# A change to a kernel

A Trainium2 kernel in Tile for eight cores. Each change is traced through the code before it is run; then its result is given, and at the end why.

## The inputs

From the reference program:

~~~python
D_MODEL = 1024
BATCH = 1
SEQ = 1024
DEPTH = 1
N_META = 16
CHUNK = 128
PAD = CHUNK - N_META
RET_HEADS = 4
RET_QK_DIM = 128
RET_V_DIM = 256
SWA_Q_HEADS = 16
SWA_KV_HEADS = 4
SWA_GROUP = SWA_Q_HEADS // SWA_KV_HEADS
SWA_HEAD_DIM = 64
SWA_WINDOW = 128
D_FF = 4 * D_MODEL
EPS = 1e-6
RET_QK_W = RET_HEADS * RET_QK_DIM
RET_V_W = RET_HEADS * RET_V_DIM
SWA_Q_W = SWA_Q_HEADS * SWA_HEAD_DIM
SWA_KV_W = SWA_KV_HEADS * SWA_HEAD_DIM
IN_SPLITS = (RET_QK_W, RET_QK_W, RET_V_W, RET_V_W, SWA_Q_W, SWA_KV_W, SWA_KV_W, D_MODEL, D_MODEL)
D_IN = 2 * RET_QK_W + 2 * RET_V_W + SWA_Q_W + 2 * SWA_KV_W + 2 * D_MODEL
kernel_name = 'hybrid_retention_swa_block'
_drawn_inputs = setup_float32
def setup_float32(seed: int = 0) -> dict:
    key = jax.random.key(0)
    ks = jax.random.split(key, 16)
    f = jnp.float32
    nrm = lambda k, shape, scale: jax.random.normal(k, shape, f) * scale
    return {
        'x': nrm(ks[0], (BATCH, SEQ, D_MODEL), 1.0),
        'meta_tokens': nrm(ks[1], (N_META, D_MODEL), 1.0),
        'mix_norm_g': 1.0 + nrm(ks[2], (DEPTH, D_MODEL), 0.02),
        'w_in': nrm(ks[3], (DEPTH, D_MODEL, D_IN), D_MODEL ** -0.5),
        'ret_norm_g': 1.0 + nrm(ks[4], (DEPTH, RET_HEADS, RET_V_DIM), 0.02),
        'q_norm_g': 1.0 + nrm(ks[5], (DEPTH, SWA_HEAD_DIM), 0.02),
        'k_norm_g': 1.0 + nrm(ks[6], (DEPTH, SWA_HEAD_DIM), 0.02),
        'sinks': nrm(ks[7], (DEPTH, SWA_Q_HEADS), 0.5),
        'w_ret_branch': nrm(ks[8], (DEPTH, RET_V_W, D_MODEL), RET_V_W ** -0.5),
        'w_swa_branch': nrm(ks[9], (DEPTH, SWA_Q_W, D_MODEL), SWA_Q_W ** -0.5),
        'w_out': nrm(ks[10], (DEPTH, D_MODEL, D_MODEL), D_MODEL ** -0.5),
        'mlp_norm_g': 1.0 + nrm(ks[11], (DEPTH, D_MODEL), 0.02),
        'w_up': nrm(ks[12], (DEPTH, D_MODEL, D_FF), D_MODEL ** -0.5),
        'w_down': nrm(ks[13], (DEPTH, D_FF, D_MODEL), D_FF ** -0.5),
    }
def setup_float32(seed=0):
    import zlib
    import numpy as np
    out = dict(_drawn_inputs(seed))
    spreads = {}
    factors = {'mix_norm_g': 3.69,
     'ret_norm_g': 8.0,
     'q_norm_g': 8.0,
     'k_norm_g': 8.0,
     'sinks': 8.0,
     'mlp_norm_g': 3.228}
    for name, (base, spread) in spreads.items():
        noise = np.random.default_rng([zlib.crc32(name.encode()), seed]).standard_normal(out[name].shape)
        drawn = base * np.exp(spread * noise) if base else spread * noise
        out[name] = __import__('jax').numpy.asarray(drawn.astype(out[name].dtype))
    for name, factor in factors.items():
        out[name] = (out[name] * factor).astype(out[name].dtype)
    return out
def setup_inputs():
    return {k: jnp.asarray(v).astype(jnp.bfloat16) for k, v in setup_float32(0).items()}
~~~

## The kernel

This version passes the check below. Parts that the changes do not touch are left out, as marked.

~~~python
import numpy as np
import ml_dtypes
import concourse.bass as bass
from concourse import mybir
F32 = mybir.dt.float32
BF = mybir.dt.bfloat16
ACTF = mybir.ActivationFunctionType
ALU = mybir.AluOpType
AX = mybir.AxisListType
D = 1024
EPS = 1e-6
RING = 12
GROUPS = [list(range(8))]
T0 = 504
C_VDEC, C_ODEC, C_FLAG, C_NSLOPE, C_HALO, C_MB = 0, 5, 9, 10, 14, 16
NC_TAB = C_MB + 256
def input_shard_spec():
    return {}
def _tables():
    tab = np.zeros((8, 128, NC_TAB), np.float64)
    i = np.arange(128)
    for c in range(8):
        p, j = c // 2, c % 2
        lg = np.log1p(-(2.0 ** (-5.0 - p)))
        for b in range(4):
            t = j * 512 + b * 128 + i
            tab[c, :, C_VDEC + b] = np.exp(-lg * (t - T0)) * 128.0**-0.5
            tab[c, :, C_ODEC + b] = 256 * EPS * np.exp(-2 * lg * (t - T0))
        if j == 0:
            tab[c, :16, C_VDEC + 4] = np.exp(-lg * (i[:16] - 16 - T0)) * 128.0**-0.5
        tab[c, :, C_FLAG] = j
        slopes = 2.0 ** (-8.0 * np.arange(1, 17) / 16)
        tab[c, :, C_NSLOPE : C_NSLOPE + 4] = -slopes[p * 4 : p * 4 + 4][None]
        tab[c, :, C_HALO] = -1e30 if j == 0 else 0.0
        mb = tab[c, :, C_MB:].reshape(128, 4, 4, 16)
# ... lines 36 to 50 left out
    return tab.astype(np.float32), dm.astype(np.float32), cb.astype(bf)
def kernel(tc, ins, outs):
# ... lines 53 to 66 left out
    with (
        tc.sbuf_pool(name="const", bufs=1) as cp,
        tc.sbuf_pool(name="work", bufs=2) as wp,
        tc.psum_pool(name="mm", bufs=3) as pm,
        tc.psum_pool(name="qk", bufs=2) as pq,
        tc.psum_pool(name="tr", bufs=2) as pt,
        tc.psum_pool(name="st", bufs=1) as ps,
    ):
# ... lines 75 to 77 left out
        def ring(nm):
            return wp.tile([128, 8, 512], BF, name=nm, tag="ring", bufs=RING)
        cb = cp.tile([128, 258], BF, name="cb")
        nc.sync.dma_start(out=cb[:], in_=cb_d[:, :])
        ident = cb[:, 0:128]
# ... lines 83 to 85 left out
        xt = [cp.tile([16 if t == 5 else 128, D], BF, name=f"xt{t}", tag=f"x{t}") for t in range(7)]
        def ldx(t, row):
            nc.sync.dma_start(out=xt[t][:], in_=x[bass.ds(row, 128), :])
# ... lines 89 to 91 left out
        nc.scalar.dma_start(out=xt[5][:], in_=meta[:, :])
# ... lines 93 to 99 left out
        wq = ring("wq")
        nc.sync.dma_start(out=wq[:, :, 128:384], in_=w_in[:, :, bass.ds(sp4 * 256 + 3072, 256)])
        nc.sync.dma_start(out=wq[:, :, 0:128], in_=w_in[:, :, bass.ds(sp4 * 128, 128)])
        wrg = ring("wrg")
        nc.sync.dma_start(out=wrg[:, :, 0:256], in_=w_in[:, :, bass.ds(sp4 * 256 + 2048, 256)])
        wgt = ring("wgt")
        for n in range(2):
            nc.sync.dma_start(
                out=wgt[:, :, n * 256 : n * 256 + 256], in_=w_in[:, :, bass.ds(sp4 * 256 + 4608 + n * 1024, 256)]
            )
        gpid = nc.gpsimd.partition_id()
        gp4 = gpid // 2
        tab = cp.tile([128, NC_TAB], F32, name="tab")
        nc.gpsimd.dma_start(out=tab[:], in_=tab_d[bass.ds(gpid, 1), :, :].rearrange("o p c -> p (o c)"))
        negh = cp.tile([128, 4], F32, name="negh")
        nc.gpsimd.memset(negh[:], -0.5)
        dist = cp.tile([128, 256], F32, name="dist")
        nc.gpsimd.dma_start(out=dist[:], in_=dm_d[:, :])
        sink_b = cp.tile([128, 4], BF, name="sink_b")
        nc.gpsimd.dma_start(out=sink_b[:], in_=ins["sinks"][0:1, bass.ds(gp4 * 4, 4)].to_broadcast([128, 4]))
        vec2 = cp.tile([12, 128], BF, name="vec2")
        nc.gpsimd.dma_start(out=vec2[0:8, :], in_=ins["mlp_norm_g"][0].rearrange("(k p) -> k p", p=128))
        nc.gpsimd.dma_start(out=vec2[8:10, :], in_=ins["ret_norm_g"][0, bass.ds(gp4, 1), :].rearrange("o (k p) -> (o k) p", p=128))
        for r, nm in ((10, "q_norm_g"), (11, "k_norm_g")):
            nc.gpsimd.dma_start(
                out=vec2[r : r + 1, :].rearrange("a (h d) -> a h d", h=2),
                in_=ins[nm][0:1, :].unsqueeze(1).to_broadcast([1, 2, 64]),
            )
        nc.gpsimd.dma_start(out=xt[6][0:64, :], in_=x[bass.ds(gpid * 64, 64), :])
        nc.gpsimd.dma_start(out=xt[6][64:128, :], in_=x[bass.ds(gpid * 64 + 512, 64), :])
        bulk = []
        def wpiece(nm, src):
            w = ring(nm)
            d = nc.sync.dma_start(out=w[:], in_=src)
            if len(bulk) >= 2:
                tc.add_manual_dep(
                    d.ins,
                    bulk[-2].ins.name,
                    mybir.DependencyInfo(mybir.DependencyClass.Sync, mybir.DependencyReason.DATA),
                    reason="bulk loads stay two deep",
                )
            bulk.append(d)
            return w
        half = lambda w, n: w[:, :, n * 512 : n * 512 + 512]
        wb = [[wpiece(f"w{b}{n}", half(w, n)) for n in range(2)] for b, w in (("r", w_r), ("s", w_s))]
        wo = [wpiece(f"wo{n}", half(w_o, n)) for n in range(2)]
        wu = [wpiece(f"wu{n}", half(w_u, n)) for n in range(8)]
        wd = [wpiece(f"wd{n}", w_d[:, (n % 4) * 8 : (n % 4) * 8 + 8, (n // 4) * 512 : (n // 4) * 512 + 512]) for n in range(8)]
        kT = cp.tile([128, 2, 656], BF, name="kT")
        nc.vector.memset(kT[:], 0.0)
        vmeta = cp.tile([128, 4, 64], BF, name="vmeta")
        nc.vector.memset(vmeta[:], 0.0)
        onesf = cp.tile([128, 128], F32, name="onesf")
        nc.vector.memset(onesf[:], 1.0)
        onesb = cp.tile([128, 1], BF, name="onesb")
        nc.vector.memset(onesb[:], 1.0)
        gm = cp.tile([128, 8], F32, name="gm")
        gv = cp.tile([128, 12], F32, name="gv")
        g_mix, g_mlp, g_ret = gm[:], gv[:, 0:8], gv[:, 8:10]
        xg = cp.tile([128, 8, 656], BF, name="xg", tag="xgt")
        xoT = cp.tile([128, 8, 128], BF, name="xoT")
        F7 = lambda nm: cp.tile([128, 7], F32, name=nm)
        ss, mse, rs, rs2, vsc, e64, eo, rsh, rs8 = (
            F7(n) for n in ("ss", "mse", "rs", "rs2", "vsc", "e64", "eo", "rsh", "rs8")
        )
        rows = lambda t: slice(0, 16 if t == 5 else 128)
        toks = lambda t: slice(t * 128, t * 128 + (16 if t == 5 else 128))
        def vec_cols(dst, src, n):
            vec_ps = pt.tile([128, n], BF, name="tr", tag="tr")
            nc.tensor.transpose(vec_ps[:], src[:], ident[0:n, 0:n])
            nc.vector.tensor_copy(dst, vec_ps[:])
        def rms_pow(o, a, e, n):
            nc.gpsimd.tensor_scalar(o, a, e, None, ALU.add)
            nc.gpsimd.tensor_tensor(o, o, n, ALU.pow)
        def prep(t):
            p, n = rows(t), rows(t).stop
            tp = pt.tile([128, 8, 128], BF, name="tr", tag="tr")
            for k in range(8):
                nc.tensor.transpose(tp[:, k, 0:n], xt[t][:, k * 128 : k * 128 + 128], ident[p, p])
            if t == 6:
# ... lines 180 to 194 stand in the diff
                nc.vector.reciprocal(rs2[p, c], mse[p, c])
            nc.vector.tensor_scalar(e64[p, c], mse[p, c], 64 * EPS, None, ALU.mult)
            if t != 4:
                vt = 4 if t == 5 else t
                nc.vector.tensor_tensor(vsc[p, c], rs2[p, c], tab[p, C_VDEC + vt : C_VDEC + vt + 1], ALU.mult)
        ktok, vtil, vsw, kn = {}, {}, {}, {}
        ssk = F7("ssk")
        rkn = F7("rkn")
# ... lines 203 to 217 stand in the diff
                ktok[t] = cp.tile([p.stop, 128], BF, name=f"ktok{t}")
                nc.scalar.copy(ktok[t][:], kp[p, 0:128])
                vtil[t] = cp.tile([p.stop, 256], BF, name=f"vtil{t}")
                nc.vector.tensor_scalar(vtil[t][:], kp[p, 128:384], vsc[p, c], None, ALU.mult)
            rms_pow(rkn[p, c], ssk[p, c], e64[p, c], negh[p, 0:1])
        def kv2(t):
            p, c = rows(t), slice(t, t + 1)
            kp = kps[t]
            vsw[t] = cp.tile([p.stop, 64], BF, name=f"vsw{t}")
            nc.vector.tensor_scalar(vsw[t][:], kp[p, 448:512], rs[p, c], None, ALU.mult)
            kn[t] = cp.tile([p.stop, 2, 64], BF, name=f"kn{t}")
            nc.vector.tensor_scalar(
                kn[t][:], kp[p, 384:448].unsqueeze(1).to_broadcast([p.stop, 2, 64]), rkn[p, c], None, ALU.mult
            )
        def s_update(t, n):
            nc.tensor.matmul(s_ps[:], lhsT=ktok[t][:], rhs=vtil[t][:], start=n == 0, stop=True, skip_group_check=True)
            nc.scalar.copy(s_loc[n][:], s_ps[:])
        gqk = cp.tile([128, 1], F32, name="gqk")
        sink = cp.tile([128, 4], F32, name="sink")
        bias = cp.tile([128, 4, 3, 128], F32, name="bias", tag="bias")
        def scales():
            nc.vector.tensor_scalar(rsh[:, 0:4], rs[:, 0:4], 0.5, None, ALU.mult)
            nc.vector.tensor_scalar(rs8[:, 0:4], rs[:, 0:4], 8.0, None, ALU.mult)
            nc.vector.tensor_tensor(eo[:, 0:4], mse[:, 0:4], tab[:, C_ODEC : C_ODEC + 4], ALU.mult)
            nc.vector.scalar_tensor_tensor(gqk[:], gv[:, 10:11], 8.0, gv[:, 11:12], ALU.mult, ALU.mult)
            nc.vector.tensor_copy(sink[:], sink_b[:])
        def biases():
            for h in range(4):
                nc.vector.tensor_scalar(
                    bias[:, h, 1:3, :],
                    dist[:].rearrange("p (a c) -> p a c", a=2),
                    tab[:, C_NSLOPE + h : C_NSLOPE + h + 1],
                    None,
                    ALU.mult,
                )
            nc.vector.tensor_scalar(bias[:, :, 0, :], bias[:, :, 1, :], tab[:, C_HALO : C_HALO + 1], None, ALU.add)
        qn, sqT, qps, rqs = {}, {}, {}, {}
        def qs(b):
            qp = pq.tile([128, 256], F32, name="qk", tag="qk") if b < 2 else pm.tile([128, 256], F32, name="mm", tag="mm")
            qps[b] = qp
            for k in range(8):
                nc.tensor.matmul(
                    qp[:], lhsT=xg[:, k, toks(b)], rhs=wq[:, k, 128:384], start=k == 0, stop=k == 7
                )
            sqj = wp.tile([128, 256], F32, name="sqj", tag="sqj")
            nc.scalar.activation(sqj[:], qp[:], ACTF.Square)
            ssq = wp.tile([128, 4], F32, name="ssq", tag="ssq")
            nc.vector.reduce_sum(ssq[:], sqj[:].rearrange("p (h d) -> p h d", h=4), axis=AX.X)
            rq = wp.tile([128, 4], F32, name="rq", tag="rq")
            rms_pow(rq[:], ssq[:], e64[:, b : b + 1], negh[:])
            rqs[b] = rq
        def qnorm(b):
            qn[b] = wp.tile([128, 4, 64], BF, name="qn", tag="qn")
            nc.vector.tensor_tensor(
                qn[b][:],
                qps[b][:].rearrange("p (h d) -> p h d", h=4),
                rqs[b][:].unsqueeze(2).to_broadcast([128, 4, 64]),
                ALU.mult,
            )
        def qt(b):
            tp = pt.tile([128, 2, 128], BF, name="tr", tag="tr")
            for f in range(2):
                nc.tensor.transpose(tp[:, f, :], qn[b][:].rearrange("p h d -> p (h d)")[:, f * 128 : f * 128 + 128], ident)
            sqT[b] = cp.tile([128, 2, 128], BF, name=f"sqT{b}")
            nc.scalar.copy(sqT[b][:], tp[:])
        def ktr():
            ktp = pt.tile([128, 656], BF, name="tr", tag="tr")
            for n, t in enumerate((4, 0, 1, 2, 3, 5)):
                m = rows(t).stop
# ... lines 287 to 376 stand in the diff
        scT = cp.tile([128, 4, 128], BF, name="scT")
        sg, yr_ = {}, {}
        s_in = cp.tile([128, 256], BF, name="s_in")
# ... lines 380 to 390 stand in the diff
                nc.tensor.transpose(krp[:, b * 128 : b * 128 + 128], ktok[b][:], ident)
            nc.scalar.copy(rkT[:], krp[:])
        def rscore():
            scp = pm.tile([128, 4, 128], F32, name="mm", tag="mm")
            for b in range(4):
# ... lines 396 to 411 stand in the diff
            nc.tensor.matmul(op[:], lhsT=rqT[:, s], rhs=s_in[:], start=False, stop=True)
            junk = wp.tile([128, 256], BF, name="junko", tag="junko")
            c = slice(b, b + 1)
# ... lines 415 to 420 stand in the diff
            s = slice(b * 128, b * 128 + 128)
            yp = pt.tile([128, 2, 128], BF, name="tr", tag="tr")
            for f in range(2):
                nc.tensor.transpose(yp[:, f, :], yr_[b][:, f * 128 : f * 128 + 128], ident)
            for f in range(2):
                nc.scalar.mul(yr_send[:, f, s], yp[:, f, :], g_ret[:, f : f + 1])
        rsb = cp.tile([128, 512], F32, name="rsb", tag="x5")
        tg_send = [cp.tile([128, 2, 512], BF, name=f"tg_send{br}", tag=f"x{2 + br}") for br in range(2)]
        def rowscale():
            dg = cp.tile([128, 4, 128], F32, name="dg", tag="x4")
            nc.vector.tensor_tensor(
                dg[:],
                ident.unsqueeze(1).to_broadcast([128, 4, 128]),
                rsh[:, 0:4].unsqueeze(2).to_broadcast([128, 4, 128]),
                ALU.mult,
            )
            rb_ps = pm.tile([128, 4, 128], F32, name="mm", tag="mm")
# ... lines 438 to 451 stand in the diff
        sched.__enter__()
        s_all = cp.tile([128, 8, 256], BF, name="s_all")
        yr_recv = cp.tile([128, 2, 512], BF, name="yr_recv")
        yw_recv = cp.tile([128, 2, 512], BF, name="yw_recv")
        tg_recv = [cp.tile([128, 2, 512], BF, name=f"tg_recv{br}") for br in range(2)]
        with tc.collective(
            replica_groups=GROUPS,
            shared_outs=[s_all[:], yr_recv[:], yw_recv[:], tg_recv[0][:], tg_recv[1][:]],
            sems=5,
        ) as cc:
            def a2a(i, dst, src):
                inc = cc.remote_dma_broadcast_einops(
                    dst[:], src[:], remote_sem=cc.sems[i], rearrange="R p f (S t) -> S p f (R t)"
# ... lines 465 to 539 stand in the diff
                s_all[:, bass.ds((vpid // 2) * 2, 1), :].rearrange("p o f -> p (o f)"),
                tab[:, C_FLAG : C_FLAG + 1],
# ... lines 542 to 568 stand in the diff
            nc.gpsimd.tensor_tensor(xg2[:], xoT[:], g_mlp.unsqueeze(2).to_broadcast([128, 8, 128]), ALU.mult)
            hg2 = cp.tile([128, 8], F32, name="hg2")
            nc.vector.tensor_scalar(hg2[:], g_mlp, 0.5, None, ALU.mult)
            mg = cp.tile([128, 8, 128], BF, name="mg", tag="x4")
            mr = cp.tile([128, 8, 128], F32, name="mr", tag="s_all2")
            for br, recv in ((0, yr_recv), (1, yw_recv)):
                for g in range(4):
                    bp = pm.tile([128, 2, 128], F32, name="mm", tag="mm")
                    for m in range(2):
                        for kk in range(8):
                            pr_, f = kk // 2, kk % 2
                            c0 = (g % 2) * 256 + m * 128
                            nc.tensor.matmul(
                                bp[:, m, :],
                                lhsT=wb[br][g // 2][:, kk, c0 : c0 + 128],
                                rhs=recv[:, f, pr_ * 128 : pr_ * 128 + 128],
                                start=kk == 0,
                                stop=kk == 7,
                            )
                    s = slice(g * 2, g * 2 + 2)
                    tgv = tg_recv[br][:, :, g * 128 : g * 128 + 128]
                    if br == 0:
                        nc.vector.scalar_tensor_tensor(mr[:, s, :], tgv, 1.0, bp[:], ALU.add, ALU.mult)
                    else:
                        t2 = wp.tile([128, 2, 128], F32, name="t2", tag="t2")
                        nc.vector.scalar_tensor_tensor(t2[:], tgv, 1.0, bp[:], ALU.add, ALU.mult)
                        nc.vector.tensor_tensor(mg[:, s, :], t2[:], mr[:, s, :], ALU.add)
            h1T = cp.tile([128, 8, 128], BF, name="h1T", tag="x0")
            h1g = cp.tile([128, 8, 128], BF, name="h1g", tag="x1")
            for g in range(4):
                hp_ = pm.tile([128, 2, 128], F32, name="mm", tag="mm")
                for m in range(2):
                    c0 = (g % 2) * 256 + m * 128
                    for k in range(8):
                        nc.tensor.matmul(
                            hp_[:, m, :], lhsT=wo[g // 2][:, k, c0 : c0 + 128], rhs=mg[:, k, :], start=k == 0, stop=k == 7
                        )
                for m in range(2):
                    mm_ = g * 2 + m
                    nc.vector.scalar_tensor_tensor(
                        h1g[:, mm_, :], hp_[:, m, :], hg2[:, mm_ : mm_ + 1], xg2[:, mm_, :], ALU.mult, ALU.add
                    )
                nc.vector.scalar_tensor_tensor(
# ... lines 612 to 621 stand in the diff
                        lhsT=wu[q][:, k, m * 128 : m * 128 + 128],
                        rhs=h1g[:, k, :],
                        start=k == 0,
                        stop=k == 7,
                    )
# ... lines 627 to 645 stand in the diff
        with tc.collective(replica_groups=GROUPS, shared_outs=[fallA[:], fallB[:]], sems=3) as cc2:
            for i, (fall, c0, w) in enumerate(((fallA, 0, 512), (fallB, 512, 256), (fallB, 768, 256))):
                n, o = c0 // 512, c0 % 512
                dp = pm.tile([128, w], F32, name="mm", tag="mm")
                for k in range(32):
                    nc.tensor.matmul(
                        dp[:], lhsT=uT[:, k, :], rhs=wd[n * 4 + k // 8][:, k % 8, o : o + w], start=k == 0, stop=k == 31
                    )
                fin = cp.tile([128, w], BF, name=f"fin{i}")
                nc.vector.scalar_tensor_tensor(fin[:], dp[:], rm[:], h1[:, c0 : c0 + w], ALU.mult, ALU.add)
                inc = cc2.remote_dma_broadcast_einops(
                    fall[:, :, o : o + w], fin[:], remote_sem=cc2.sems[i], repeat="R p f -> S p R f"
                )
                cc2.wait_inc(cc2.sems[i], inc, acquire=[fall[:, :, o : o + w]])
                for jj in range(2):
                    (nc.sync if jj == 0 else nc.scalar).dma_start(
                        out=ov[jj, :, :, c0 : c0 + w], in_=fall[jj * 64 : jj * 64 + 64, :, o : o + w]
                    )
        sched.__exit__(None, None, None)
~~~

## The check

Each version is built for the chip and then run in the instruction-level simulator with its race detector on. The run must end, and the outputs must be finite and agree with the reference within bounds. A version can fail by a data race, a semaphore race, a deadlock, NaN or inf, wrong values, a read of memory that it has not written, or a refusal by the build. The simulator fills memory that was never written with NaN and refuses most reads of bytes that still belong to an earlier tile. Tile gives a tile its slot at its first write; tiles of one tag take their slots in the order in which the code first writes them, while other ready work may be reordered; a deadlock over slots is found when the kernel is built.

## Change 1, to the kernel above

~~~diff
--- before.py
+++ after.py
@@ -180,15 +180,15 @@
                 nc.scalar.copy(xoT[:], tp[:])
                 return
             nc.vector.tensor_tensor(
-                xg[:, 0:5, toks(t)], tp[:, 0:5, 0:n], g_mix[:, 0:5].unsqueeze(2).to_broadcast([128, 5, n]), ALU.mult
-            )
-            for k in range(5, 8):
-                nc.scalar.mul(xg[:, k, toks(t)], tp[:, k, 0:n], g_mix[:, k : k + 1])
-        def xsq(t):
+                xg[:, :, toks(t)], tp[:, :, 0:n], g_mix.unsqueeze(2).to_broadcast([128, 8, n]), ALU.mult
+            )
+        def xsqA(t):
+            p = rows(t)
+            junk = wp.tile([128, D], BF, name="junk", tag="z")
+            nc.scalar.activation(junk[p, :], xt[t][:], ACTF.Square, accum_out=ss[p, t : t + 1])
+        def xsqD(t):
             p = rows(t)
             c = slice(t, t + 1)
-            junk = wp.tile([128, D], BF, name="junk", tag="z")
-            nc.scalar.activation(junk[p, :], xt[t][:], ACTF.Square, accum_out=ss[p, c])
             nc.vector.tensor_scalar(mse[p, c], ss[p, c], 1.0 / D, EPS, ALU.mult, ALU.add)
             nc.gpsimd.tensor_tensor(rs[p, c], mse[p, c], negh[p, 0:1], ALU.pow)
             if t != 4:
@@ -203,15 +203,19 @@
         s_ps = ps.tile([128, 256], F32, name="s_ps", tag="st")
         s_loc = [cp.tile([128, 256], BF, name=f"s_loc{b}") for b in range(5)]
         kps = {}
-        def kv(t):
-            p, c = rows(t), slice(t, t + 1)
-            kp = pm.tile([128, 512], F32, name="mm", tag="mm")
-            kps[t] = kp
-            for lo, hi in ((384, 512),) if t == 4 else ((128, 384), (0, 128), (384, 512)):
+        def kvm(t, parts=((128, 384), (0, 128), (384, 512))):
+            p = rows(t)
+            if t not in kps:
+                kps[t] = pm.tile([128, 512], F32, name="mm", tag="mm")
+            kp = kps[t]
+            for lo, hi in parts:
                 for k in range(8):
                     nc.tensor.matmul(
                         kp[p, lo:hi], lhsT=xg[:, k, toks(t)], rhs=wkv[:, k, lo:hi], start=k == 0, stop=k == 7
                     )
+        def kve(t):
+            p, c = rows(t), slice(t, t + 1)
+            kp = kps[t]
             junk = wp.tile([128, 64], BF, name="junkk", tag="junkk")
             nc.scalar.activation(junk[p, :], kp[p, 384:448], ACTF.Square, accum_out=ssk[p, c])
             if t != 4:
@@ -287,90 +291,108 @@
                 nc.tensor.transpose(ktp[:, n * 128 : n * 128 + m], kn[t][:].rearrange("p a b -> p (a b)"), ident[0:m, 0:m])
             nc.vector.tensor_scalar(kT[0:64, 0, :], ktp[0:64, :], gqk[0:64, :], None, ALU.mult)
             nc.vector.tensor_scalar(kT[64:128, 1, :], ktp[64:128, :], gqk[64:128, :], None, ALU.mult)
-        sc_, pr_, den_, nm_, yw_ = {}, {}, {}, {}, {}
         yw_send = cp.tile([128, 2, 512], BF, name="yw_send", tag="x1")
+        smeta = cp.tile([128, 16, 16], F32, name="smeta")
+        negm0 = cp.tile([128, 16], F32, name="negm0")
+        W = [{} for _ in range(4)]
+        def metas():
+            smp = ps.tile([128, 16, 16], F32, name="smp", tag="st")
+            for b in range(4):
+                for h in range(4):
+                    nc.tensor.matmul(
+                        smp[:, b * 4 + h, :], lhsT=sqT[b][:, h // 2, :], rhs=kT[:, h % 2, 640:656], start=True, stop=True
+                    )
+            nc.vector.tensor_tensor(
+                smeta[:], smp[:], tab[:, C_MB : C_MB + 256].rearrange("p (a m) -> p a m", m=16), ALU.add
+            )
+            nc.vector.tensor_reduce(negm0[:], smeta[:], AX.X, ALU.max, negate=True)
         def QK(b):
-            smp = ps.tile([128, 4, 16], F32, name="smp", tag="st")
-            for h in range(4):
-                nc.tensor.matmul(
-                    smp[:, h, :], lhsT=sqT[b][:, h // 2, :], rhs=kT[:, h % 2, 640:656], start=True, stop=True
-                )
-            qks = []
+            w = W[b]
+            w["qk"] = []
             for hp in range(2):
                 qk = pq.tile([128, 2, 256], F32, name="qk", tag="qk")
-                qks.append(qk)
+                w["qk"].append(qk)
                 for hh in range(2):
                     nc.tensor.matmul(
                         qk[:, hh, :], lhsT=sqT[b][:, hp, :], rhs=kT[:, hh, b * 128 : b * 128 + 256], start=True, stop=True
                     )
-            sc = wp.tile([128, 4, 272], F32, name="sc", tag="sc")
-            m0 = wp.tile([128, 4], F32, name="m0", tag="m0")
-            mx = wp.tile([128, 4], F32, name="mx", tag="mx")
-            nm = wp.tile([128, 4], F32, name="nm", tag="nm")
-            es = wp.tile([128, 4], F32, name="es", tag="es")
-            nc.vector.tensor_tensor(
-                sc[:, :, 0:16],
-                smp[:],
-                tab[:, C_MB + b * 64 : C_MB + b * 64 + 64].rearrange("p (h m) -> p h m", h=4),
-                ALU.add,
-            )
-            nc.vector.reduce_max(m0[:], sc[:, :, 0:16], axis=AX.X)
-            nc.vector.tensor_tensor(m0[:], m0[:], sink[:], ALU.max)
-            for h in range(4):
+            w["sc"] = wp.tile([128, 4, 272], F32, name="sc", tag="sc")
+            for nm in ("mx", "nm", "es", "den"):
+                w[nm] = wp.tile([128, 4], F32, name=nm, tag=nm)
+            w["pr"] = wp.tile([128, 4, 272], BF, name="pr", tag="pr")
+        def meta_cols(b):
+            nc.gpsimd.tensor_copy(W[b]["sc"][:, :, 0:16], smeta[:, b * 4 : b * 4 + 4, :])
+        def scores(b, hp):
+            w = W[b]
+            for hh in range(2):
+                h = hp * 2 + hh
                 nc.vector.tensor_tensor_reduce(
-                    sc[:, h, 16:272].rearrange("p (a c) -> p a c", a=2),
-                    qks[h // 2][:, h % 2, :].rearrange("p (a c) -> p a c", a=2),
+                    w["sc"][:, h, 16:272].rearrange("p (a c) -> p a c", a=2),
+                    w["qk"][hp][:, hh, :].rearrange("p (a c) -> p a c", a=2),
                     bias[:, h, 0:3:2, :] if b == 0 else bias[:, h, 1:3, :],
                     1.0,
-                    m0[:, h : h + 1],
+                    sink[:, h : h + 1],
                     ALU.add,
                     ALU.max,
-                    mx[:, h : h + 1],
-                )
-            nc.vector.tensor_scalar(nm[:], mx[:], -1.0, None, ALU.mult)
-            nc.vector.tensor_tensor(es[:], sink[:], mx[:], ALU.subtract)
-            den = wp.tile([128, 4], F32, name="den", tag="den")
-            pr = wp.tile([128, 4, 272], BF, name="pr", tag="pr")
-            for h in range(4):
+                    w["mx"][:, h : h + 1],
+                )
+            c = slice(hp * 2, hp * 2 + 2)
+            nc.vector.scalar_tensor_tensor(
+                w["nm"][:, c], w["mx"][:, c], -1.0, negm0[:, b * 4 + hp * 2 : b * 4 + hp * 2 + 2], ALU.mult, ALU.min
+            )
+        def exps(b, hp):
+            w = W[b]
+            for h in (hp * 2, hp * 2 + 1):
                 nc.scalar.activation(
-                    pr[:, h, :], sc[:, h, :], ACTF.Exp, bias=nm[:, h : h + 1], accum_out=den[:, h : h + 1]
-                )
-            nc.scalar.activation(es[:], es[:], ACTF.Exp)
-            prm = wp.tile([128, 4, 32], BF, name="prm", tag="prm")
-            nc.gpsimd.tensor_copy(prm[:], pr[:, :, 0:32])
-            nc.gpsimd.tensor_tensor(den[:], den[:], es[:], ALU.add)
-            pr_[b] = (pr, prm, den)
-        pT_ = {}
+                    w["pr"][:, h, :], w["sc"][:, h, :], ACTF.Exp, bias=w["nm"][:, h : h + 1], accum_out=w["den"][:, h : h + 1]
+                )
+            if hp == 1:
+                nc.gpsimd.tensor_tensor(w["es"][:], sink[:], w["nm"][:], ALU.add)
+                nc.scalar.activation(w["es"][:], w["es"][:], ACTF.Exp)
+                w["prm"] = wp.tile([128, 4, 32], BF, name="prm", tag="prm")
+                nc.gpsimd.tensor_copy(w["prm"][:], w["pr"][:, :, 0:32])
+                nc.gpsimd.tensor_tensor(w["den"][:], w["den"][:], w["es"][:], ALU.add)
         def PT(b):
-            pr, prm, den = pr_[b]
-            pp = pt.tile([128, 4, 2, 128], BF, name="tr", tag="tr")
+            w = W[b]
+            w["pp"] = pt.tile([128, 4, 2, 128], BF, name="tr", tag="tr")
             for h in range(4):
                 for kk in range(2):
-                    nc.tensor.transpose(pp[:, h, kk, :], pr[:, h, 16 + kk * 128 : 144 + kk * 128], ident)
-            pmt = pt.tile([128, 128], BF, name="tr", tag="tr")
-            nc.tensor.transpose(pmt[:], prm[:].rearrange("p h m -> p (h m)"), ident)
-            pT = wp.tile([128, 4, 2, 128], BF, name="pT", tag="pT")
-            pmT = wp.tile([128, 128], BF, name="pmT", tag="pmT")
-            nc.vector.tensor_copy(pT[:], pp[:])
-            nc.scalar.copy(pmT[:], pmt[:])
-            nc.vector.reciprocal(den[:], den[:])
-            pT_[b] = (pT, pmT)
+                    nc.tensor.transpose(w["pp"][:, h, kk, :], w["pr"][:, h, 16 + kk * 128 : 144 + kk * 128], ident)
+            w["pmt"] = pt.tile([128, 128], BF, name="tr", tag="tr")
+            nc.tensor.transpose(w["pmt"][:], w["prm"][:].rearrange("p h m -> p (h m)"), ident)
+        def PTe(b):
+            w = W[b]
+            w["pT"] = wp.tile([128, 4, 2, 128], BF, name="pT", tag="pT")
+            w["pmT"] = wp.tile([128, 128], BF, name="pmT", tag="pmT")
+            nc.vector.tensor_copy(w["pT"][:], w["pp"][:])
+            nc.scalar.copy(w["pmT"][:], w["pmt"][:])
         def PV(b):
-            pT, pmT = pT_[b]
-            den = pr_[b][2]
+            w = W[b]
             yo = pm.tile([128, 4, 64], F32, name="mm", tag="mm")
+            w["yo"] = yo
+            for h in range(4):
+                nc.tensor.matmul(
+                    yo[:, h, :], lhsT=w["pT"][:, h, 0, :], rhs=vsw[4 if b == 0 else b - 1][:], start=h == 0, stop=False
+                )
+                nc.tensor.matmul(yo[:, h, :], lhsT=w["pT"][:, h, 1, :], rhs=vsw[b][:], start=False, stop=False)
             nc.tensor.matmul(
-                yo[:].rearrange("p h d -> p (h d)"), lhsT=pmT[:], rhs=vmeta[:].rearrange("p h d -> p (h d)"), start=True, stop=False
-            )
-            for h in range(4):
-                nc.tensor.matmul(yo[:, h, :], lhsT=pT[:, h, 0, :], rhs=vsw[4 if b == 0 else b - 1][:], start=False, stop=False)
-                nc.tensor.matmul(yo[:, h, :], lhsT=pT[:, h, 1, :], rhs=vsw[b][:], start=False, stop=h == 3)
-            yw_[b] = wp.tile([128, 4, 64], BF, name="yw", tag="yw")
-            nc.vector.tensor_tensor(yw_[b][:], yo[:], den[:].unsqueeze(2).to_broadcast([128, 4, 64]), ALU.mult)
+                yo[:].rearrange("p h d -> p (h d)"),
+                lhsT=w["pmT"][:],
+                rhs=vmeta[:].rearrange("p h d -> p (h d)"),
+                start=False,
+                stop=True,
+            )
+        def PVe(b):
+            w = W[b]
+            nc.vector.reciprocal(w["den"][:], w["den"][:])
+            w["yw"] = wp.tile([128, 4, 64], BF, name="yw", tag="yw")
+            nc.vector.tensor_tensor(w["yw"][:], w["yo"][:], w["den"][:].unsqueeze(2).to_broadcast([128, 4, 64]), ALU.mult)
         def YT(b):
             ywp = pt.tile([128, 2, 128], BF, name="tr", tag="tr")
             for f in range(2):
-                nc.tensor.transpose(ywp[:, f, :], yw_[b][:].rearrange("p h d -> p (h d)")[:, f * 128 : f * 128 + 128], ident)
+                nc.tensor.transpose(
+                    ywp[:, f, :], W[b]["yw"][:].rearrange("p h d -> p (h d)")[:, f * 128 : f * 128 + 128], ident
+                )
             nc.scalar.copy(yw_send[:, :, b * 128 : b * 128 + 128], ywp[:])
         rqT = cp.tile([128, 512], BF, name="rqT")
         rkT = cp.tile([128, 512], BF, name="rkT")
@@ -380,11 +402,14 @@
         sso = F7("sso")
         rso = F7("rso")
         yr_send = cp.tile([128, 2, 512], BF, name="yr_send", tag="x0")
-        def rq_proj():
-            qp = pm.tile([128, 512], F32, name="mm", tag="mm")
-            for k in range(8):
-                nc.tensor.matmul(qp[:], lhsT=wq[:, k, 0:128], rhs=xg[:, k, 0:512], start=k == 0, stop=k == 7)
-            nc.scalar.copy(rqT[:], qp[:])
+        rqp = []
+        def rq_proj(half):
+            if half == 0:
+                rqp.append(pm.tile([128, 512], F32, name="mm", tag="mm"))
+            for k in range(half * 4, half * 4 + 4):
+                nc.tensor.matmul(rqp[0][:], lhsT=wq[:, k, 0:128], rhs=xg[:, k, 0:512], start=k == 0, stop=k == 7)
+            if half == 1:
+                nc.scalar.copy(rqT[:], rqp[0][:])
         def rk_tr():
             krp = pt.tile([128, 512], BF, name="tr", tag="tr")
             for b in range(4):
@@ -396,16 +421,21 @@
                 s = slice(b * 128, b * 128 + 128)
                 nc.tensor.matmul(scp[:, b, :], lhsT=rkT[:, s], rhs=rqT[:, s], start=True, stop=True)
             nc.vector.tensor_tensor(scT[:], scp[:], cmask.unsqueeze(1).to_broadcast([128, 4, 128]), ALU.mult)
+        gps = {}
         def rg(b):
             gp = pm.tile([128, 256], F32, name="mm", tag="mm")
+            gps[b] = gp
             for k in range(8):
                 nc.tensor.matmul(gp[:], lhsT=xg[:, k, toks(b)], rhs=wrg[:, k, 0:256], start=k == 0, stop=k == 7)
+        def rge(b):
+            gp = gps[b]
             th = wp.tile([128, 256], BF, name="th", tag="th")
             nc.scalar.activation(th[:], gp[:], ACTF.Tanh, scale=rsh[:, b : b + 1])
             sg[b] = cp.tile([128, 256], BF, name=f"sg{b}")
             nc.vector.scalar_tensor_tensor(sg[b][:], th[:], 1.0, gp[:], ALU.add, ALU.mult)
         def ro(b):
             op = pm.tile([128, 256], F32, name="mm", tag="mm")
+            gps[b] = op
             s = slice(b * 128, b * 128 + 128)
             nc.tensor.matmul(op[:], lhsT=scT[:, b, :], rhs=vtil[b][:], start=True, stop=False)
             nc.tensor.matmul(op[:], lhsT=rqT[:, s], rhs=s_loc[b][:], start=False, stop=False)
@@ -415,6 +445,8 @@
             nc.scalar.activation(junk[:], op[:], ACTF.Square, accum_out=sso[:, c])
             rms_pow(rso[:, c], sso[:, c], eo[:, c], negh[:, 0:1])
             nc.gpsimd.tensor_tensor(rso[:, c], rso[:, c], rs8[:, c], ALU.mult)
+        def roe(b):
+            op, c = gps[b], slice(b, b + 1)
             yr_[b] = wp.tile([128, 256], BF, name="yr", tag="yr")
             nc.vector.scalar_tensor_tensor(yr_[b][:], op[:], rso[:, c], sg[b][:], ALU.mult, ALU.mult)
         def roT(b):
@@ -438,14 +470,17 @@
             for b in range(4):
                 nc.tensor.matmul(rb_ps[:, b, :], lhsT=onesf[:], rhs=dg[:, b, :], start=True, stop=True)
             nc.scalar.copy(rsb[:], rb_ps[:].rearrange("p a b -> p (a b)"))
-        def gate(m):
-            gp = pm.tile([128, 512], F32, name="mm", tag="mm")
-            for k in range(8):
+        def gate(m, half):
+            if half == 0:
+                gps["g", m] = pm.tile([128, 512], F32, name="mm", tag="mm")
+            gp = gps["g", m]
+            for k in range(half * 4, half * 4 + 4):
                 nc.tensor.matmul(
                     gp[:], lhsT=wgt[:, k, m * 128 : m * 128 + 128], rhs=xg[:, k, 0:512], start=k == 0, stop=k == 7
                 )
+        def gatee(m):
             z = wp.tile([128, 512], F32, name="z", tag="z")
-            nc.vector.tensor_tensor(z[:], gp[:], rsb[:], ALU.mult)
+            nc.vector.tensor_tensor(z[:], gps["g", m][:], rsb[:], ALU.mult)
             nc.scalar.activation(tg_send[m // 2][:, m % 2, :], z[:], ACTF.Tanh)
         ET = mybir.EngineType
         sched = tc.manual_schedule(engines={ET.PE, ET.DVE, ET.Activation, ET.Pool})
@@ -465,75 +500,110 @@
                 )
                 cc.wait_inc(cc.sems[i], inc, acquire=[dst[:]])
             vec_cols(gm[:], vec, 8)
+            xsqA(0)
             prep(0)
-            xsq(0)
+            xsqA(5)
             prep(5)
-            xsq(5)
-            kv(0)
+            xsqD(0)
+            kvm(0, ((128, 384), (0, 128)))
+            xsqA(1)
             prep(1)
+            xsqD(5)
+            kvm(0, ((384, 512),))
+            kve(0)
+            xsqA(2)
+            kvm(5)
+            xsqD(1)
+            kv2(0)
+            kve(5)
+            prep(2)
+            xsqD(2)
+            xsqA(3)
+            kvm(1)
             biases()
-            xsq(1)
-            kv(5)
-            kv2(0)
+            kve(1)
+            kv2(5)
             s_update(5, 0)
-            prep(2)
-            xsq(2)
-            kv(1)
-            kv2(5)
             s_update(0, 1)
             prep(3)
-            xsq(3)
-            kv(2)
+            xsqD(3)
+            xsqA(4)
+            kvm(2)
+            kve(2)
             kv2(1)
             s_update(1, 2)
             prep(4)
-            xsq(4)
-            kv(3)
+            xsqD(4)
+            kvm(3)
+            kve(3)
             kv2(2)
             s_update(2, 3)
             vec_cols(gv[:], vec2, 12)
-            kv(4)
+            kvm(4, ((384, 512),))
+            kve(4)
             kv2(3)
+            qs(0)
             s_update(3, 4)
+            kv2(4)
+            scales()
             for h in range(4):
                 nc.gpsimd.tensor_copy(vmeta[h * 32 : h * 32 + 16, h, :], vsw[5][:])
-            scales()
-            qs(0)
-            kv2(4)
             inc = cc.remote_dma_broadcast_einops(
                 s_all[:], s_loc[4][:], remote_sem=cc.sems[0], repeat="R p f -> S p R f"
             )
             cc.wait_inc(cc.sems[0], inc, acquire=[s_all[:]])
             qs(1)
-            qnorm(0)
             ktr()
             qs(2)
-            qnorm(1)
+            qnorm(0)
             qt(0)
             qs(3)
+            qnorm(1)
+            qt(1)
+            rq_proj(0)
+            QK(0)
             qnorm(2)
-            qt(1)
-            QK(0)
-            rq_proj()
+            qt(2)
+            scores(0, 0)
+            rq_proj(1)
             qnorm(3)
-            qt(2)
+            qt(3)
+            scores(0, 1)
+            metas()
+            meta_cols(0)
             rk_tr()
-            qt(3)
+            exps(0, 0)
+            rg(0)
+            exps(0, 1)
+            rge(0)
+            PT(0)
             QK(1)
+            meta_cols(1)
+            PTe(0)
+            scores(1, 0)
             rscore()
-            PT(0)
-            rg(0)
             PV(0)
+            exps(1, 0)
+            PVe(0)
+            scores(1, 1)
+            rg(1)
+            exps(1, 1)
+            rge(1)
+            YT(0)
+            rg(2)
+            PT(1)
             QK(2)
-            rg(1)
-            YT(0)
-            PT(1)
-            rg(2)
+            meta_cols(2)
+            PTe(1)
+            scores(2, 0)
             PV(1)
-            QK(3)
+            exps(2, 0)
+            PVe(1)
+            rge(2)
+            scores(2, 1)
             rg(3)
+            exps(2, 1)
             YT(1)
-            PT(2)
             vpid = nc.vector.partition_id()
             nc.vector.tensor_scalar(
                 s_in[:],
@@ -542,27 +612,51 @@
                 None,
                 ALU.mult,
             )
+            rge(3)
             ro(0)
+            PT(2)
+            QK(3)
+            meta_cols(3)
+            PTe(2)
+            scores(3, 0)
             ro(1)
             PV(2)
+            exps(3, 0)
+            roe(0)
+            PVe(2)
+            scores(3, 1)
             roT(0)
+            gate(0, 0)
+            roe(1)
+            exps(3, 1)
+            roT(1)
+            YT(2)
+            gate(0, 1)
+            PT(3)
             ro(2)
-            YT(2)
-            PT(3)
-            roT(1)
             ro(3)
+            PTe(3)
             PV(3)
             rowscale()
+            PVe(3)
+            YT(3)
+            a2a(2, yw_recv, yw_send)
+            roe(2)
+            roe(3)
             roT(2)
             roT(3)
             a2a(1, yr_recv, yr_send)
-            YT(3)
-            a2a(2, yw_recv, yw_send)
-            gate(0)
-            gate(1)
+            gatee(0)
+            gate(1, 0)
+            gate(1, 1)
+            gatee(1)
             a2a(3, tg_recv[0], tg_send[0])
-            gate(2)
-            gate(3)
+            gate(2, 0)
+            gate(2, 1)
+            gatee(2)
+            gate(3, 0)
+            gate(3, 1)
+            gatee(3)
             a2a(4, tg_recv[1], tg_send[1])
             prep(6)
             xg2 = cp.tile([128, 8, 128], F32, name="xg2", tag="bias")
@@ -612,10 +706,12 @@
                     h1T[:, g * 2 : g * 2 + 2, :], hp_[:], 0.5, xoT[:, g * 2 : g * 2 + 2, :], ALU.mult, ALU.add
                 )
         uT = cp.tile([128, 32, 128], BF, name="uT", tag="xgt")
+        h2 = cp.tile([128, 8, 128], BF, name="h2", tag="x2")
+        rm = cp.tile([128, 1], F32, name="rm")
+        h1 = cp.tile([128, D], BF, name="h1", tag="x3")
         for q in range(8):
             up = pm.tile([128, 4, 128], F32, name="mm", tag="mm")
             for m in range(4):
-                ft = q * 4 + m
                 for k in range(8):
                     nc.tensor.matmul(
                         up[:, m, :],
@@ -627,19 +723,19 @@
             ur = wp.tile([128, 4, 128], BF, name="ur", tag="th")
             nc.scalar.activation(ur[:], up[:], ACTF.Relu)
             nc.vector.tensor_tensor(uT[:, q * 4 : q * 4 + 4, :], ur[:], ur[:], ALU.mult)
-        h2 = cp.tile([128, 8, 128], BF, name="h2", tag="x2")
-        nc.scalar.activation(h2[:], h1T[:], ACTF.Square)
-        ssp = pm.tile([128, 1], F32, name="mm", tag="mm")
-        for k in range(8):
-            nc.tensor.matmul(ssp[:], lhsT=h2[:, k, :], rhs=onesb[:], start=k == 0, stop=k == 7)
-        rm = cp.tile([128, 1], F32, name="rm")
-        nc.vector.tensor_scalar(rm[:], ssp[:], 1.0 / D, EPS, ALU.mult, ALU.add)
-        nc.vector.reciprocal(rm[:], rm[:])
-        htp = pt.tile([128, 8, 128], BF, name="tr", tag="tr")
-        for k in range(8):
-            nc.tensor.transpose(htp[:, k, :], h1T[:, k, :], ident)
-        h1 = cp.tile([128, D], BF, name="h1", tag="x3")
-        nc.scalar.copy(h1[:], htp[:].rearrange("p a b -> p (a b)"))
+            if q == 1:
+                nc.scalar.activation(h2[:], h1T[:], ACTF.Square)
+            if q == 3:
+                ssp = ps.tile([128, 1], F32, name="ssp", tag="st")
+                for k in range(8):
+                    nc.tensor.matmul(ssp[:], lhsT=h2[:, k, :], rhs=onesb[:], start=k == 0, stop=k == 7)
+                nc.vector.tensor_scalar(rm[:], ssp[:], 1.0 / D, EPS, ALU.mult, ALU.add)
+                nc.vector.reciprocal(rm[:], rm[:])
+            if q == 4:
+                htp = pt.tile([128, 8, 128], BF, name="tr", tag="tr")
+                for k in range(8):
+                    nc.tensor.transpose(htp[:, k, :], h1T[:, k, :], ident)
+                nc.scalar.copy(h1[:], htp[:].rearrange("p a b -> p (a b)"))
         ov = out[0].rearrange("(j r t) d -> j t r d", j=2, r=8)
         fallA = ring("fallA")
         fallB = ring("fallB")
~~~

### Trace

1. The diff in order:
- `prep`: one DVE multiply over 8 blocks of `xg` replaces a DVE/ACT split. `xsq` splits into `xsqA` (ACT, tag `z`) and `xsqD`.
- `kv` becomes `kvm` (PE, tag `mm`) and `kve`.
- Attention: `QK` splits into `metas` (one `smp` [128,16,16], tag `st`), `QK` (tag `qk`), `meta_cols` (Pool), `scores` (DVE) and `exps` (ACT). `PT` splits off `PTe`, and `PV` splits off `PVe`, with the meta matmul moved last.
- Retention and gates: `rq_proj(half)`, `rg`/`rge`, `ro`/`roe`, `gate(m, half)`/`gatee`. All of these PSUM tiles use tag `mm`.
- The call order is rewritten.
- MLP: `h2`, `rm`, `h1`, `ssp` (now tag `st`) and `htp` move inside the `q` loop.

2. `prep`, `xsqA`, `xsqD`. `g_mix` is `gm[:]`, 8 columns, written by `vec_cols(gm[:], vec, 8)` ahead of `prep(0)`. `tp` is [128,8,128] BF, 2048 bytes, one bank. `xsqA(t)` writes `ss[p, t : t + 1]`. Is every `ss` column written before `xsqD` reads it? A(0), A(5), D(0), A(1), D(5), A(2), D(1), D(2), A(3), D(3), A(4), D(4): each A precedes its D. Closed.

3. `metas`. `smp` is 16·16·4 = 1024 bytes, one bank. Its tag `st` has one slot, held before by `s_ps`, whose last access is the copy in `s_update(3, 4)`, called well before. `metas()` follows `qt(3)` and `ktr()`, so all four `sqT` and `kT` exist. Each of the 16 matmuls uses start=True on its own columns, and nothing accumulates across them, so clearing the bank's bits harms nothing. `C_MB` holds 256 columns, which matches. Sound.

4. `scores`. The maximum is now seeded with `sink`, and `nm = min(-mx, negm0)` is minus the maximum over local scores, sink and meta scores. `es = exp(sink + nm)` equals the old value. `mx` is written one column per head, and columns 0:2 and 2:4 are read after their own pair. `meta_cols(b)` precedes `exps(b, 0)` in each case: 0, 1, 2, 3. Pool reads `smeta`, which is SBUF, so no Pool access to PSUM arises. Sound.

5. `PV`. h=0 uses start=True, which clears the written-bits of the bank. The first matmul of h=1..3 then overwrites and sets bits, and the second adds. The meta matmul over all 256 columns adds last with stop=True. By the Trainium skill's PSUM page, a matmul without `first_mm` overwrites where the bit is clear and adds where it is set, so the sum is the same. `PVe` takes the reciprocal of `den` after `exps(b, 1)` added `es`. Sound.

6. Tag `qk`, two slots. `qs(0)` and `qs(1)` take both, and `qnorm(0)`, `qnorm(1)` come before `QK(0)`. `QK(1)` follows `scores(0, 1)`, `QK(2)` follows `scores(1, 1)`, `QK(3)` follows `scores(2, 1)`. No cycle.

7. Tag `tr`, two slots. `PT` fills both (`pp`, `pmt`), and `PTe` drains both. Between `PT(b)` and `PTe(b)` no other `tr` tile is written: PT(0), QK(1), PTe(0); PT(3), ro(2), ro(3), PTe(3). No cycle.

8. Tag `rq`, two slots. `qs(2)` writes a third `rq` on Pool before `qnorm(0)` reads the first. Does that lock? Pool waits on DVE's `qnorm(0)`, whose operands are `qps[0]` and the first `rq`. DVE's own work in `qs(2)` is only `reduce_sum`, which needs nothing from the blocked Pool instruction. `qs(3)` against `qnorm(1)` is alike. It closes per engine queue.

9. Tag `mm`, three slots (`tc.psum_pool(name="mm", bufs=3)`). First writes, numbered, with the last reader of the tile three earlier:
- 1 kps0, 2 kps5, 3 kps1.
- 4 kps2 (after `kv2(0)`), 5 kps3 (after `kv2(5)`), 6 kps4 (after `kv2(1)`).
- 7 `qs(2)` (after `kv2(2)`), 8 `qs(3)` (after `kv2(3)`), 9 `rqp` (after `kv2(4)`).
- 10 `rg(0)` (after `qnorm(2)`), 11 `scp` (after `qnorm(3)`), 12 yo0 (after the `rqT` copy).
- 13 `rg(1)` (after `rge(0)`), 14 `rg(2)` (after the `scT` product), 15 yo1 (after `PVe(0)`).
- 16 `rg(3)` (after `rge(1)`), 17 `ro(0)` (after `rge(2)`), 18 `ro(1)` (after `PVe(1)`).
- 19 yo2 (after `rge(3)`), 20 `gate(0, 0)` (after `roe(0)`), 21 `ro(2)` (after `roe(1)`), 22 `ro(3)` (after `PVe(2)`).
- 23 yo3 in `PV(3)`: the last reader of tile 20 is `gatee(0)`.

10. Is any of the three slots free at 23? The calls are `gate(0, 1)`, `PT(3)`, `ro(2)`, `ro(3)`, `PTe(3)`, `PV(3)`, `rowscale()`, `PVe(3)`, `YT(3)`, `a2a(2, ...)`, `roe(2)`, `roe(3)`, `roT(2)`, `roT(3)`, `a2a(1, ...)`, `gatee(0)`. At `PV(3)` the live tiles are gate 0 (read by `gatee(0)`), op2 (read by `roe(2)`) and op3 (read by `roe(3)`). The earlier ops 0 and 1 and yo2 are drained, but that leaves three live tiles in three slots, and yo3 is a fourth.

11. Can one of those readers run first? All three are on DVE: `scalar_tensor_tensor` in `roe` and `tensor_tensor` in `gatee`. `sched = tc.manual_schedule(engines={ET.PE, ET.DVE, ET.Activation, ET.Pool})` is entered before the calls, so DVE keeps the written order. Ahead of `roe(2)` on DVE stands `PVe(3)`, whose `tensor_tensor` reads `w["yo"]`, the tile that PE cannot start. So PE's `PV(3)` waits for DVE's `roe(2)`, which stands behind `PVe(3)`, which waits for `PV(3)`. The cycle closes.

12. The old order escaped this: `ro` held its own `yr_` product, and `gate(0)` came after `PV(3)` and `rowscale()`. In the new order gate 0 also cannot drain early, because `gatee(0)` needs `rsb`, whose source `rb_ps` in `rowscale()` is the next `mm` tile behind yo3.

13. Remaining places. `yr` (two slots): `roe(2)` follows `roT(0)`, and `roe(3)` follows `roT(1)`. `h2` (tag `x2`) and `h1` (tag `x3`) are first written after the `tg_send` broadcasts are issued. `ssp` takes the `st` slot after `smp` is read. `onesb` is written by a memset. New SBUF is about 1 KiB for `smeta`, while `m0` is dropped. Nothing earlier than step 11 fails.

14. Weighing: the arithmetic of the split functions holds, and tags `st`, `qk`, `tr`, `rq` and `yr` close. The `mm` tag needs four live banks at `PV(3)` with three slots, and every releasing instruction lies behind the blocked one in the fixed DVE order. This is certain under the written order and is met when the slots are allotted. The forecast is a deadlock, found at build.

Verdict before the run: it deadlocks (chance of passing: 4 in 100).

### Result

The version deadlocked.

~~~text
concourse.bass_interp.DeadlockException: Deadlock detected!
Tile wu5_183 (needed by I-184, InstDMACopy from kernel.py::133) is waiting for a slot of tag 'ring' of pool 'work' (bufs=12); all of that tag's slots are held by wgt_141, wo0_169, wo1_171, wr0_161, wr1_163, ws0_165, ws1_167, wu0_173, wu1_175, wu2_177, wu3_179, wu4_181.
Tile mm_1073 (needed by I-1074, InstMatmult from kernel.py::374) is waiting for a slot of tag 'mm' (without tag= or offset=, a tile's tag is its name) of pool 'mm' (bufs=3); all of that tag's slots are held by mm_1013, mm_1051, mm_1060.
If the tiles on a line above must be live at the same time, raise bufs= for their tag or give some of them another tag.
Core 0, ins I-186, InstDMACopy from kernel.py::133 deadlocked waiting for instruction I-184, InstDMACopy from kernel.py::133 to start in instruction I-186
Core 0, ins I-188, InstDMACopy from kernel.py::133 deadlocked waiting for instruction I-184, InstDMACopy from kernel.py::133 to complete in instruction I-188
Core 0, ins I-196, InstDMACopy from kernel.py::133 deadlocked waiting for instruction I-192, InstDMACopy from concourse/kernel
~~~

## Trying a fix

Step 11 holds: `mm_1073` is yo3, and `mm_1013`, `mm_1051`, `mm_1060` are gate 0, op2, op3; the `ring` line follows from the stalled gates. DVE must drain op2 and op3 before `PV(3)`. Separately, `scores(0, 0)` and `scores(0, 1)` read `negm0` before `metas()` writes it.

~~~diff
--- before.py
+++ after.py
@@ -565,11 +565,11 @@
             qnorm(2)
             qt(2)
-            scores(0, 0)
             rq_proj(1)
             qnorm(3)
             qt(3)
-            scores(0, 1)
             metas()
             meta_cols(0)
+            scores(0, 0)
+            scores(0, 1)
             rk_tr()
             exps(0, 0)
@@ -637,4 +637,6 @@
             ro(3)
             PTe(3)
+            roe(2)
+            roe(3)
             PV(3)
             rowscale()
@@ -642,6 +644,4 @@
             YT(3)
             a2a(2, yw_recv, yw_send)
-            roe(2)
-            roe(3)
             roT(2)
             roT(3)
~~~

With both `roe` calls ahead, only gate 0 is live at `PV(3)`, leaving slots for yo3 and `rb_ps`. `roT(0)` and `roT(1)` already freed both `yr` slots. `metas()` needs `qt(3)` and `ktr()`, both earlier, and `QK(1)` still follows `scores(0, 1)`, so tag `qk` closes. The remaining risk is the run in the simulator and left-out lines, which the deadlock kept from being tried. Chance of passing: 85 in 100.

The patched version passed the check.

The run confirms that the patched version, which was not run on a chip, closes the deadlock, and it cures the fault. Neither hunk was tested alone, so the `negm0` read rests on the code. "DVE must drain op2 and op3 before `PV(3)`" is too strong: by count `roe(2)` alone frees a slot for yo3, and `PVe(3)` then frees one for `rb_ps`. Given up are the early `scores(0, ...)` and the place of `roe(3)` behind `PVe(3)`.

## Why change 1 failed

The rule comes from `bufs=3` and the order fixed by `manual_schedule`: with every slot held, a PSUM tile can start only if the reads that free some slot do not wait for that tile, directly or behind other work on their engine. Before the change, `ro` made its own `yr_` product and `gate(0)` came after `PV(3)`, so there the `ro` tiles' reads stood ahead of the reads of yo3 on DVE, and no gate tile was held.

On a chip. The build stops while the instructions are being ordered, so no program exists and nothing reaches a chip.

The trace in hindsight. The forecast was right, by the right cause. Steps 9 to 11 decided it.

Step 4 is false where it closes with "Sound": "`nm = min(-mx, negm0)` is minus the maximum over local scores, sink and meta scores". For b = 0, `scores(0, 0)` and `scores(0, 1)` read `negm0` before `metas()` first writes it. Step 13's "Nothing earlier than step 11 fails" and step 14's "the arithmetic of the split functions holds" are false for the same reason. This read of unwritten memory is a second fault, hidden by the build's deadlock and not run by itself. The patched version lacks it: both calls follow `metas()`.

To carry over. When a reordering splits a PSUM tile's matmuls from its evacuation, count the live tiles of the tag at each new first write. Where no slot is left, check that the instructions that release some slot do not wait for the new tile, through data or through the fixed engine order. Also check that every table computed once, such as `negm0`, is written before the first call that reads it.
